# A change to a kernel

A Trainium2 kernel in raw Bass. Each change is traced through the code before it is run; then its result is given, and at the end why.

## The inputs

From the reference program:

~~~python
D_MODEL = 1024
BATCH = 1
SEQ = 256
DEPTH = 1
MIX_WIDTH = 256
CONV_K = 3
GMLP_GROUPS = 4
GMLP_CHUNK = 128
HEAD_DIM = 64
SB_HEADS = MIX_WIDTH // HEAD_DIM
FOX_HEADS = MIX_WIDTH // HEAD_DIM
Q_BLOCK = 128
N_BRANCH = 4
FFN_HIDDEN = -(-8 * D_MODEL // (3 * 256)) * 256
EPS = 1e-6
IN_SPLIT_SIZES = (MIX_WIDTH, MIX_WIDTH, MIX_WIDTH, 2 * MIX_WIDTH, MIX_WIDTH, MIX_WIDTH, MIX_WIDTH,
                  MIX_WIDTH, MIX_WIDTH, MIX_WIDTH, FOX_HEADS, N_BRANCH * D_MODEL)
N_IN = sum(IN_SPLIT_SIZES)
GRID_W = 64
CTX_LEN = 256
N_HEADS = 8
HEAD_DIM_2 = D_MODEL // 16
QK_W = N_HEADS * 2 * HEAD_DIM_2
V_W = N_HEADS * 2 * HEAD_DIM_2
ATTN_SCALE = HEAD_DIM_2 ** -0.5
ROT_FREQS = HEAD_DIM_2 // 4
ROPE_BASE = 10000.0
LAMBDA_STD = 0.1
F_GROUPS = 4
F_GROUP_DIM = D_MODEL // 8
F_W = F_GROUPS * F_GROUP_DIM
Q_OFF = 0
K_OFF = Q_OFF + QK_W
V_OFF = K_OFF + QK_W
F_OFF = V_OFF + V_W
GA_OFF = F_OFF + F_W
GF_OFF = GA_OFF + D_MODEL
PROJ_W = GF_OFF + D_MODEL
N_GROUPS = 4
def setup_inputs(seed=0):
    out = dict(first_inputs(seed))
    for name, value in second_inputs(seed + 1).items():
        if name != "x":
            out[name + "_2"] = value
    return out
def setup_inputs(seed=0):
    import zlib
    import numpy as np
    out = dict(_drawn_inputs(seed))
    spreads = {}
    factors = {'gmlp_ln_g': 5.027,
     'gmlp_ln_b': 8.0,
     'fox_q_norm_g': 7.164,
     'fox_k_norm_g': 6.886,
     'b_mod_2': 3.91,
     'norm1_g_2': 8.0,
     'norm2_g_2': 7.775,
     'lam_q1_2': 64.0,
     'lam_k1_2': 64.0,
     'lam_q2_2': 6.037,
     'lam_k2_2': 5.57,
     'subln_g_2': 8.0,
     'b_router_group_2': 8.0,
     'b_router_expert_2': 8.0,
     'final_g_2': 8.15}
    for name, (base, spread) in spreads.items():
        noise = np.random.default_rng([zlib.crc32(name.encode()), seed]).standard_normal(out[name].shape)
        drawn = base * np.exp(spread * noise) if base else spread * noise
        out[name] = __import__('jax').numpy.asarray(drawn.astype(out[name].dtype))
    for name, factor in factors.items():
        out[name] = (out[name] * factor).astype(out[name].dtype)
    return out
~~~

## The kernel

This version passes the check below. Parts that the changes do not touch are left out, as marked.

~~~python
from contextlib import ExitStack
import numpy as np
import concourse.bass as bass
from concourse import mybir
F32 = mybir.dt.float32
F32R = mybir.dt.float32r
ALU = mybir.AluOpType
ACT = mybir.ActivationFunctionType
AX = mybir.AxisListType
P = 128
D = 1024
SEQ = 256
KT = D // P
TT = SEQ // P
# ... lines 15 to 17 left out
FFN_GROUPS = -(-FFN // 512)
HEADS1 = 4
# ... lines 20 to 25 stand in the diff
COL = 512
SLOT = 4 * COL
RING = 4
# ... lines 29 to 34 left out
def shape_tables():
    i = np.arange(P)
    parts = {}
# ... lines 38 to 41 left out
    strict = (i[:, None] < i[None, :]) * 1.0
# ... lines 43 to 61 left out
    parts["dft_tok"] = dft.reshape(TT, P, 2 * SEQ).transpose(1, 0, 2).reshape(P, -1)
    w = 2 * np.pi * np.outer(i, i) / P
# ... lines 64 to 75 stand in the diff
    ROWS[_name] = (sum(n for _, n in ROWS.values()), _n)
N_ROWS = sum(n for _, n in ROWS.values())
def plan_chunks(a):
    def cols(w, start, n=COL):
        return w[:, start:start + n].rearrange("(k p) n -> p k n", p=P)
# ... lines 81 to 107 left out
    gate, up, down = (a[f"w_exp_{n}_2"][0] for n in ("gate", "up", "down"))
# ... lines 109 to 115 left out
def plan_units(chunks):
    pieces, units, of_chunk = [], [], []
    for c, (name, src) in enumerate(chunks):
        _, ks, n = src.shape
        split = not name.startswith("mod")
        per_piece = 4 if n <= COL else 2
        per_unit = per_piece // 2 if split else per_piece
        maker = None if not split else "dve" if name in ("ffn_g", "ffn_u", "ffn_o", "eg", "eu", "ed") else "pool"
        of_chunk.append([])
        for k0 in range(0, ks, per_piece):
            kn = min(per_piece, ks - k0)
            pieces.append(dict(chunk=c, k0=k0, ks=kn, n=n, units=[]))
# ... lines 128 to 134 stand in the diff
            unit["split"] = counts["split"]
            unit["lo"] = counts[unit["maker"]]
# ... lines 137 to 142 left out
def block_pair_kernel(nc, a, out):
    chunks = plan_chunks(a)
    pieces, units, units_of = plan_units(chunks)
    index = {}
# ... lines 147 to 150 left out
    with ctx:
        def sb(name, shape, dt=F32):
            return ctx.enter_context(nc.sbuf_tensor(name, shape, dt))
        sems = {}
        def sem(name):
            if name not in sems:
# ... lines 157 to 163 stand in the diff
        acts = sb("acts", [P, 10240], F32R)
        arena = sb("arena", [P, 19456])
# ... lines 166 to 169 left out
        bs = sb("bs", [P, 2, P])
        bf = sb("bf", [P, HEADS1])
# ... lines 172 to 177 stand in the diff
        PM = ctx.enter_context(nc.psum_tensor("mix_ps", [P, 4, 512], F32))
        def at(start, *dims):
            n = int(np.prod(dims))
            v = arena[:, start:start + n]
            if len(dims) == 1:
                return v
            names = "abcd"[:len(dims)]
            return v.rearrange(f"p ({' '.join(names)}) -> p {' '.join(names)}", **dict(zip(names, dims)))
        def tab(name, *dims):
            s, n = TABLE_AT[name]
            v = tables[:, s:s + n]
            if not dims:
                return v
            names = "abcd"[:len(dims)]
            return v.rearrange(f"p ({' '.join(names)}) -> p {' '.join(names)}", **dict(zip(names, dims)))
# ... lines 193 to 198 left out
        ident = tab("ident")
        ones = tab("ones")
# ... lines 201 to 203 left out
        SQ, SK, SV = at(8712, 2, SEQ), at(9224, 2, SEQ), at(9736, TT, MIX)
# ... lines 205 to 209 left out
        WS, WST = at(16408, 4, P), at(17432, 4, P)
# ... lines 211 to 220 left out
        QT = at(0, KT, SEQ)
        KTT = at(2048, KT, 2 * SEQ)
# ... lines 223 to 225 left out
        FN = at(14336, TT, COL)
        DT = at(15360, 2, 512)
        PP = at(16384, 2, 2, 512)
        RAW = at(16384, 2, 2, SEQ)
        ROT = at(17408, 2, 2, SEQ)
        AA = at(18432, 2, 512)
        CTX = at(14336, TT, D)
        XN2, JUNK2 = at(16384, TT, D), at(18432, D)
        SB = at(0, KT, P)
        G1 = at(1024, D)
        Y = at(2048, TT, D)
        XN3 = at(4096, TT, D)
        G2 = at(6144, D)
        JUNK3 = at(0, D)
        TF2 = at(8192, KT, SEQ)
        ACC = at(2048, TT, D)
# ... lines 242 to 252 stand in the diff
        fs = st[:, 64:160]
        ds = st[:, 160:208]
        ms = st[:, 208:416]
# ... lines 256 to 269 left out
        lo_made = {"dve": sem("lo_by_vector"), "pool": sem("lo_by_gpsimd")}
        def landed_wait(eng, i):
            eng.wait_ge(landed[i % RING], 16 * (i // RING + 1))
        def after(u, n=3):
# ... lines 274 to 282 left out
        def make_lo(eng, u):
            unit = units[u]
            eng.wait_ge(hi_made, unit["split"] + 1)
            eng.tensor_tensor(part(w_lo, u), raw_unit(u), part(w_hi, u), ALU.subtract).then_inc(lo_made[unit["maker"]], 1)
        step = {}
# ... lines 288 to 294 stand in the diff
            return step["ffn"] + (c if c < 2 else 5 + 3 * (c - 2) if c < 7 else 19)
# ... lines 296 to 299 left out
        made = [sem("pair0_made"), sem("pair1_made")]
        freed = [sem("pair0_freed"), sem("pair1_freed")]
        def pair_wait(eng, p, bank):
            eng.wait_ge(made[p % 2], 2 * (p // 2) + 1 + bank)
        def pair_free_wait(eng, p):
            if p >= 2:
                eng.wait_ge(freed[p % 2], 2 * (p // 2))
        def bank(p, b):
            return PG[:, 2 * (p % 2) + b, :]
        TURN = {"x1": 0, "merged": 1, "x2": 2, "ctx": 3, "x3": 4, "heads": 5, "y2": 6, "x4": 7}
        rows_ready, turned = sem("rows_ready"), sem("turned")
# ... lines 311 to 316 stand in the diff
                return made[p % 2], 2 * (p // 2) + 2
            name = chunks[i][0]
            c = index[name].index(i)
# ... lines 320 to 328 stand in the diff
            unit = units[u]
            if "used" in unit:
                return sem("unit_used"), unit["used"] + 1
            if chunks[unit["chunk"]][0] == "branch":
# ... lines 333 to 349 stand in the diff
            sp.wait_ge(sem("out_sent"), 16 * TT)
        @block.gpsimd
        def _(pool):
            def load(dst, src, name, n=16):
                pool.dma_start(dst, src).then_inc(sem(name), n)
# ... lines 355 to 390 left out
            def lo_up_to(u):
                while at_unit[0] <= u:
                    if units[at_unit[0]]["maker"] == "pool":
                        make_lo(pool, at_unit[0])
                    at_unit[0] += 1
# ... lines 396 to 412 left out
            load(BM[0:1, 0, :], a["b_mod_2"][:, 2 * D:3 * D], "late_in")
            load(BM[0:1, 1, :], a["b_mod_2"][:, 5 * D:6 * D], "late_in")
# ... lines 415 to 424 stand in the diff
            mm = nc.tensor.matmul
# ... lines 426 to 437 left out
            def product(c, outs, first=True, final=True):
                for u in units_of[c]:
                    product_unit(u, outs, first, final)
# ... lines 441 to 473 left out
            pe.wait_ge(sem("tables_in"), 16)
# ... lines 475 to 604 left out
            def whole(c):
                held = sorted({units[u]["piece"] for u in units_of[c]})
                for q in held:
                    landed_wait(pe, q)
                return lambda k: raw(held[k // 4])[:, k % 4, :]
# ... lines 610 to 622 left out
            def up(chunk, p, r):
                pair_free_wait(pe, p)
                product(chunk, four_cols(p, r, tiles=chunks[chunk][1].shape[2] // P))
            def down(r, e):
                return lambda t: tokens(None, t, src=hidden_at(r)[:, e % 2])
# ... lines 628 to 710 left out
            for n in range(N + 2):
                if n < N:
                    c, q = n // 4, n % 4
                    p = step["g2"] + c
                    if q == 0:
                        pair_free_wait(pe, p)
                    product_unit(units_of[index["g2"][c]][q], rows(p, lambda t: tokens(1, t)), True, True)
                    scores(n)
                if 1 <= n <= N:
# ... lines 720 to 736 stand in the diff
            pair_free_wait(pe, p + 1)
            product(index["fo"][0], [(bank(p + half, t), "rows", tokens(None, t, src=four), slice(half * COL, (half + 1) * COL), True,
                                      (made[(p + half) % 2], 1)) for half in range(2) for t in range(TT)])
            cols_ready("heads")
            for half in range(2):
                pair_free_wait(pe, step["y"] + 2 + half)
                product(index["ao"][half], rows(step["y"] + 2 + half, lambda t: tokens(0, t)))
            turn("y2", Y)
            cols_ready("y2")
# ... lines 746 to 770 stand in the diff
            chain = [0]
            def link(ins):
                chain[0] += 1
                ins.then_inc(sem("act_chain"), 1)
                act.wait_ge(sem("act_chain"), chain[0])
            at_unit = [0]
            def hi_up_to(u):
                while at_unit[0] <= min(u, len(units) - 1):
                    if units[at_unit[0]]["maker"]:
                        make_hi(act, at_unit[0])
                    at_unit[0] += 1
            def hi_for(name, c=-1):
                hi_up_to(after(units_of[index[name][c]][-1]))
# ... lines 784 to 786 left out
            def norm_squares(name, src, junk):
                j = NORM[name]
                for t in range(TT):
                    A(junk, src[:, t, :], ACT.Square, accum_out=ss[:, 2 * j + t:2 * j + t + 1]).then_inc(squares, 1)
                    act.wait_ge(squares, 2 * j + t + 1)
            def cols(name, r, full, scale=None, shift=None):
                j = TURN[name]
                for k in range(4, KT):
                    if k % 2 == 0:
                        act.wait_ge(turned, 4 * j + k // 2 + 1)
                    src = PM[:, k // 2, (k % 2) * SEQ:(k % 2 + 1) * SEQ]
# ... lines 798 to 801 left out
                    if shift is not None:
# ... lines 803 to 811 stand in the diff
            act.wait_ge(sem("consts_read"), 2)
            A(silu_c[:, :, 0], feats("c_2", 0, 8), ACT.Silu)
            A(silu_c[:, :, 1], feats("c_ctx_2", 0, 8), ACT.Silu).then_inc(sem("silu_c"), 1)
# ... lines 815 to 975 left out
            for c in range(2):
# ... lines 977 to 980 left out
                act.nop().then_inc(freed[p % 2], 2)
            cols("heads", 0, TF2)
# ... lines 983 to 989 stand in the diff
                act.wait_ge(sem("g2_rows"), c + 1)
# ... lines 991 to 1012 stand in the diff
        def _(dve):
            V_ = nc.vector
            chain = [0]
            def link(ins):
                chain[0] += 1
                ins.then_inc(sem("vec_chain"), 1)
                dve.wait_ge(sem("vec_chain"), chain[0])
# ... lines 1020 to 1036 left out
            def lo_up_to(u):
                while at_unit[0] <= min(u, len(units) - 1):
                    if units[at_unit[0]]["maker"] == "dve":
                        make_lo(dve, at_unit[0])
                    at_unit[0] += 1
            def lo_for(name, c=-1):
                lo_up_to(after(units_of[index[name][c]][-1]))
# ... lines 1044 to 1046 left out
            def cols(name, r, full, scale=None, shift=None):
                j = TURN[name]
                for k in range(4):
                    if k % 2 == 0:
                        dve.wait_ge(turned, 4 * j + k // 2 + 1)
                    src = PM[:, k // 2, (k % 2) * SEQ:(k % 2 + 1) * SEQ]
                    if scale is None:
                        ins = V_.tensor_copy(full[:, k, :], src)
                    elif shift is None:
# ... lines 1056 to 1061 stand in the diff
                dve.wait_ge(cols_act, j + 1)
                V_.tensor_tensor(place[:, r, 1, 4:KT, :], full[:, 4:KT, :], place[:, r, 0, 4:KT, :], ALU.subtract).then_inc(cols_dve, 1)
# ... lines 1064 to 1079 left out
            dve.wait_ge(sem("tables_in"), 16)
# ... lines 1081 to 1143 left out
            V_.tensor_tensor(T3, T3, tab("strict").unsqueeze(1).to_broadcast([P, 4, 384]), ALU.mult).then_inc(sem("stick_l"), 1)
# ... lines 1145 to 1208 left out
            for half in range(2):
                p = step["out1"] + half
                for t in range(TT):
# ... lines 1212 to 1215 left out
                    V_.nop().then_inc(freed[p % 2], 1)
            lo_for("out1")
            norm_rows("x2", x, XN, True)
# ... lines 1219 to 1224 stand in the diff
                    V_.tensor_tensor(buf[:, 2 * b:2 * b + 2, :], buf[:, 2 * b:2 * b + 2, :],
                                     bank(p, b).rearrange("p (j q) -> p j q", j=2), ALU.mult).then_inc(freed[p % 2], 1 if tiles == 4 else 2)
                dve.wait_ge(freed[p % 2], 2 * (p // 2 + 1))
                split(dst[:, 0, 0:tiles, :], dst[:, 1, 0:tiles, :], buf[:, 0:tiles, :], done)
# ... lines 1229 to 1328 left out
            for half in range(2):
                p = step["out2"] + half
                for t in range(TT):
# ... lines 1332 to 1334 left out
                    V_.tensor_tensor(tmp, G1[:, half * COL:(half + 1) * COL], bank(p, t), ALU.mult).then_inc(freed[p % 2], 1)
                    dve.wait_ge(freed[p % 2], 2 * (p // 2) + t + 1)
# ... lines 1337 to 1343 stand in the diff
                             ALU.add).then_inc(sem("logits_read"), 1)
            dve.wait_ge(sem("logits_read"), 1)
            lg, le = L[:, :, 0:4], L[:, :, 4:20]
            rev = tab("rev").unsqueeze(1).to_broadcast([P, TT, 4])
# ... lines 1348 to 1351 left out
            def first_max(src, top, hot, tmp):
                link(V_.tensor_reduce(top, src, AX.X, ALU.max))
                link(V_.tensor_tensor(hot, src, spread(top), ALU.is_equal))
                link(V_.tensor_tensor(hot, hot, rev, ALU.mult))
                link(V_.tensor_reduce(tmp, hot, AX.X, ALU.max))
# ... lines 1357 to 1363 stand in the diff
                                      ghot[:, t, :].unsqueeze(2).to_broadcast([P, 4, 4]), ALU.mult))
# ... lines 1365 to 1386 left out
            gates = ms[:, 176:208].rearrange("p (t g e) -> p t g e", t=TT, g=4)
# ... lines 1388 to 1421 stand in the diff
        "fox_k_norm_g", "fox_forget_b", "w_branch", "w_out", "norm_ffn_g", "w_ffn_in", "w_ffn_out", "c_2", "ctx_2",
# ... lines 1423 to 1438 left out
~~~

## The check

Each version is built for the chip and then run in the instruction-level simulator with its race detector on. The run must end, and the outputs must be finite and agree with the reference within bounds. A version can fail by a data race, a semaphore race, a deadlock, NaN or inf, wrong values, a read of memory that it has not written, or a refusal by the build. The simulator fills memory that was never written with NaN and refuses most reads of bytes that still belong to an earlier tile. The race detector takes semaphore waits and drains, with what follows from them, as order. Queue order serves between TensorE's matmuls and transposes, except in the row-tile case below; on another engine it does not order a compute instruction's write after an earlier compute instruction's read, whatever the distance. It also counts as data races, when nothing orders them, two engines on one PSUM bank and 32-partition quadrant, reads included; two matmuls from different row tiles of one tiling mode into one bank and quadrant; and two Pool instructions in which different Q7 cores both read or both write the same 16 partitions, the cores being counted from each operand's start partition. A wait on an engine's compute instruction covers its earlier compute instructions. Most reads of SBUF or PSUM bytes last written under another tensor's name are refused, padding included.

## Change 1, to the kernel above

~~~diff
--- before.py
+++ after.py
@@ -20,6 +20,9 @@
 HD = 64
 HEADS2 = 8
 NEXP = 16
+PER_GROUP = 4
+GROUPS = NEXP // PER_GROUP
+WINDOWS = GROUPS + 1
 HID = 512
 EPS = 1e-6
 NEG = -1e30
@@ -64,12 +67,14 @@
     parts["dft_cos"] = np.cos(w) / np.sqrt(P)
     parts["dft_nsin"] = -np.sin(w) / np.sqrt(P)
     parts["rev"] = np.tile(np.array([4.0, 3.0, 2.0, 1.0]), (P, 1))
+    parts["slots"] = np.tile(np.arange(WINDOWS * P), (P, 1))
     at, start = {}, 0
     for name, a in parts.items():
         at[name] = (start, a.shape[1])
         start += a.shape[1]
     return np.concatenate(list(parts.values()), 1).astype(np.float32), at
 TABLES, TABLE_AT = shape_tables()
+RESIDENT = TABLE_AT["slots"][0]
 ROWS = {}
 for _name, _n in (("norm_mix_g", 8), ("norm_ffn_g", 8), ("norm1_g_2", 8), ("norm2_g_2", 8), ("c_2", 8),
                   ("c_ctx_2", 8), ("b_mod_2", 48), ("w_conv", 6)):
@@ -128,7 +133,8 @@
             for k in range(k0, k0 + kn, per_unit):
                 pieces[-1]["units"].append(len(units))
                 of_chunk[c].append(len(units))
-                units.append(dict(piece=len(pieces) - 1, chunk=c, k0=k, ks=min(per_unit, k0 + kn - k), n=n, maker=maker))
+                maker_of = "pool" if name in ("eg", "eu", "ed") and len(of_chunk[c]) == 2 else maker
+                units.append(dict(piece=len(pieces) - 1, chunk=c, k0=k, ks=min(per_unit, k0 + kn - k), n=n, maker=maker_of))
     counts = dict(split=0, dve=0, pool=0, used=0)
     for u, unit in enumerate(units):
         if unit["maker"]:
@@ -157,7 +163,7 @@
                 sems[name] = ctx.enter_context(nc.semaphore(name))
             return sems[name]
         ring = sb("ring", [P, RING * SLOT])
-        tables = sb("tables_sb", [P, TABLES.shape[1]])
+        tables = sb("tables_sb", [P, RESIDENT])
         x = sb("x_sb", [P, TT, D])
         w_hi = sb("w_hi", [P, UNITS * UNIT], F32R)
         w_lo = sb("w_lo", [P, UNITS * UNIT], F32R)
@@ -172,6 +178,7 @@
         rb = sb("rb", [P, 20])
         modT = sb("modT", [P, 4, KT, 2])
         silu_c = sb("silu_c", [P, KT, 2])
+        crowded = sb("crowded", [1, 1], mybir.dt.int32)
         half_root = sb("half_root", [P, 16])
         st = sb("st", [P, 416])
         PG = ctx.enter_context(nc.psum_tensor("gemm_ps", [P, 4, 512], F32))
@@ -242,11 +249,24 @@
         BM = at(16384, 2, D)
         FINAL = at(18432, D)
         wr = at(7168, KT, 20)
-        SL = at(10240, 2, 4, SEQ)
+        IOTA = at(7328, WINDOWS * P)
+        ACCG = at(8192, 2, D)
+        SL = at(10240, 2, COL)
+        HROW = at(11264, 2, COL)
+        PICK = at(12288, TT, WINDOWS * P)
+        PICK_T = at(13568, WINDOWS, SEQ)
+        XF = at(14848, KT, P)
+        SLOT_GATES = at(15872, WINDOWS, NEXP)
+        rank = at(15952, TT, 4)
+        place_of = at(15960, 8)
+        XO = at(0, KT, P)
+        HO = at(1024, 4, P)
         place = acts[:, 0:8192].rearrange("p (r h k q) -> p r h k q", r=2, h=2, k=KT)
         four = acts[:, 8192:10240].rearrange("p (h k q) -> p h k q", h=2, k=4)
         def hidden_at(r):
             return acts[:, 4096 * r:4096 * (r + 1)].rearrange("p (b h k q) -> p b h k q", b=2, h=2, k=4)
+        win_T = acts[:, 0:4096].rearrange("p (b h k q) -> p b h k q", b=2, h=2, k=KT)
+        hs = acts[:, 4096:6144].rearrange("p (b h k q) -> p b h k q", b=2, h=2, k=4)
         ss = st[:, 0:16]
         rs = st[:, 16:32]
         gm = st[:, 32:64]
@@ -288,7 +308,7 @@
         n_steps = 0
         for name, n in (("in", 6), ("gate", 8), ("branch", 8), ("out1", 2), ("ffn", 20),
                         ("q", 2), ("k", 4), ("v", 4), ("f", 1), ("g2", 4), ("mod_g1", 2),
-                        ("y", 4), ("out2", 2), ("mod_g2", 2), ("exp", 2 * NEXP)):
+                        ("y", 4), ("out2", 2), ("mod_g2", 2), ("exp", NEXP)):
             step[name] = n_steps
             n_steps += n
         def mod_step(c):
@@ -311,6 +331,23 @@
         cols_dve, cols_act = sem("cols_by_vector"), sem("cols_by_scalar")
         NORM = {"x1": 0, "x2": 1, "ctx": 2, "x3": 3, "x4": 4, "last": 5}
         squares = sem("squares")
+        SIDE = {}
+        for g in range(GROUPS):
+            e = PER_GROUP * g
+            if g >= 1:
+                SIDE[e, "down"] = ("scatter", g - 1, 0)
+                SIDE[e + 1, "up"] = ("scatter", g - 1, 1)
+                SIDE[e + 1, "down"] = ("scatter", g - 1, 2)
+                SIDE[e + 2, "up"] = ("scatter", g - 1, 3)
+            if g + 1 < GROUPS:
+                SIDE[e + 1, "gate"] = ("gather", g + 1, 0)
+                SIDE[e + 2, "down"] = ("gather", g + 1, 1)
+        side_order = [("gather", 0, 0), ("gather", 0, 1)]
+        side_order += [SIDE[e, at_] for e in range(NEXP) for at_ in ("up", "gate", "down") if (e, at_) in SIDE]
+        side_at = {job: j for j, job in enumerate(side_order)}
+        side_made, side_read = sem("side_made"), sem("side_read")
+        def gathers_before(g, half):
+            return 2 * g + half
         block = ctx.enter_context(nc.Block())
         def last_product(i):
             def of_step(p):
@@ -320,9 +357,12 @@
             if name == "ffn_o":
                 return sem("ffn_made"), c + 1
             if name == "ed":
-                return sem("expert_made"), 4 * (c + 1)
+                return sem("expert_made"), 2 * (c + 1)
+            if name in ("eg", "eu"):
+                p = step["exp"] + c
+                return made[p % 2], 2 * (p // 2) + (1 if name == "eg" else 2)
             steps = {"branch": step["branch"] + 4 * c + 3, "k": step["k"] + 2 * c + 1, "v": step["v"] + 2 * c + 1,
-                     "fo": step["y"] + 1, "ao": step["y"] + 2 + c, "eg": step["exp"] + 2 * c, "eu": step["exp"] + 2 * c + 1}
+                     "fo": step["y"] + 1, "ao": step["y"] + 2 + c}
             of = {"ffn_g": gate_step, "ffn_u": up_step, "mod_T": mod_step}
             return of_step(of[name](c) if name in of else steps[name] if name in steps else step[name] + c)
         def unit_done(u):
@@ -333,17 +373,32 @@
                 p = step["branch"] + 4 * index["branch"].index(unit["chunk"]) + unit["k0"] // 2
                 return made[p % 2], 2 * (p // 2) + 2
             return last_product(unit["chunk"])
+        def whole_chunk(half, k=KT):
+            v = ring[:, half * KT * COL:(half + 1) * KT * COL]
+            return v.rearrange("p (k n) -> p k n", k=k)
         @block.sync
         def _(sp):
             for i, q in enumerate(pieces):
                 if i >= RING:
-                    u = pieces[i - RING]["units"][-1]
-                    if units[u]["maker"]:
-                        sp.wait_ge(lo_made[units[u]["maker"]], units[u]["lo"] + 1)
-                    else:
-                        sp.wait_ge(*last_product(units[u]["chunk"]))
+                    for u in pieces[i - RING]["units"]:
+                        if units[u]["maker"]:
+                            sp.wait_ge(lo_made[units[u]["maker"]], units[u]["lo"] + 1)
+                        else:
+                            sp.wait_ge(*last_product(units[u]["chunk"]))
                 src = chunks[q["chunk"]][1][:, q["k0"]:q["k0"] + q["ks"], :]
                 sp.dma_start(raw(i), src).then_inc(landed[i % RING], 16)
+            sp.wait_ge(sem("crowded_ready"), 1)
+            again = sp.value_load(crowded[0:1, 0:1], min_val=0, max_val=1)
+            with sp.If(again == 1):
+                for maker in lo_made:
+                    sp.wait_ge(lo_made[maker], 1 + max(unit["lo"] for unit in units if unit["maker"] == maker))
+                for e in range(NEXP):
+                    if e >= 1:
+                        sp.wait_ge(sem("rest_down"), e)
+                    sp.dma_start(whole_chunk(0), chunks[index["eg"][e]][1]).then_inc(sem("rest_in"), 16)
+                    sp.dma_start(whole_chunk(1), chunks[index["eu"][e]][1]).then_inc(sem("rest_in"), 16)
+                    sp.wait_ge(sem("rest_up"), e + 1)
+                    sp.dma_start(whole_chunk(0, 4), chunks[index["ed"][e]][1]).then_inc(sem("rest_in"), 16)
             for t in range(TT):
                 sp.wait_ge(sem("out_ready"), t + 1)
                 sp.dma_start(out[0, t * P:(t + 1) * P, :], XN3[:, t, :]).then_inc(sem("out_sent"), 16)
@@ -415,10 +470,12 @@
             load(FINAL, a["final_g_2"].rearrange("(o n) -> o n", o=1).partition_broadcast(P), "late_in")
             load(wr[:, :, 0:4], a["w_router_group_2"][0].rearrange("(k p) n -> p k n", p=P), "late_in")
             load(wr[:, :, 4:20], a["w_router_expert_2"][0].rearrange("(k p) n -> p k n", p=P), "late_in")
+            load(IOTA, a["tables"][:, RESIDENT:RESIDENT + WINDOWS * P], "late_in")
             lo_up_to(units_of[index["fo"][0]][-1])
             root(ds[:, 32:48])
             lo_up_to(end_of("out2"))
             norm_roots("x4")
+            lo_up_to(len(units) - 1)
             norm_roots("last")
         @block.tensor
         def _(pe):
@@ -720,17 +777,19 @@
                     probs_turn(n - 1)
                 if n >= 2:
                     heads_out(n - 2)
-            def mod_rows(name, which):
-                for c in range(2):
-                    p = step[name] + c
+            def mod_rows(name, which, c, k0=0, k1=KT):
+                p = step[name] + c
+                if k0 == 0:
                     pair_free_wait(pe, p)
-                    w = whole(index[name][c])
-                    for k in range(KT):
-                        mm(bank(p, 0), SB[:, k, :], w(k), start=(k == 0), stop=False)
-                    pe.wait_ge(sem("late_in"), 80)
+                w = whole(index[name][c])
+                for k in range(k0, k1):
+                    mm(bank(p, 0), SB[:, k, :], w(k), start=(k == 0), stop=False)
+                if k1 == KT:
+                    pe.wait_ge(sem("late_in"), 96)
                     mm(bank(p, 0), ones[0:1, :], BM[0:1, which, c * COL:(c + 1) * COL], start=False, stop=True).then_inc(made[p % 2], 2)
             pe.wait_ge(sem("sb_ready"), 1)
-            mod_rows("mod_g1", 0)
+            for c in range(2):
+                mod_rows("mod_g1", 0, c)
             turn("heads", O)
             p = step["y"]
             pair_free_wait(pe, p)
@@ -746,25 +805,134 @@
             for half in range(2):
                 pair_free_wait(pe, step["out2"] + half)
                 product(index["out2"][half], rows(step["out2"] + half, lambda t: tokens(1, t)))
-            mod_rows("mod_g2", 1)
+            mod_rows("mod_g2", 1, 0)
             turn("x4", XN3)
             cols_ready("x4")
+            pe.wait_ge(cols_act, TURN["x4"] + 1)
             for t in range(TT):
                 for k in range(KT):
                     last = mm(PM[:, 0, t * 20:(t + 1) * 20], TF2[:, k, t * P:(t + 1) * P], wr[:, k, :], start=(k == 0), stop=(k == KT - 1))
             last.then_inc(sem("logits"), 1)
-            up(index["eg"][0], step["exp"], 0)
+            mod_rows("mod_g2", 1, 1, 0, KT // 2)
+            pe.wait_ge(sem("group_hot"), 1)
+            before = tab("strict")[:, 0:P]
+            hot0, hot1 = ms[:, 44:48], ms[:, 48:52]
+            mm(PM[:, 1, 0:4], before, hot0, start=True, stop=True)
+            mm(PM[:, 1, 4:8], ones, hot0, start=True, stop=False)
+            mm(PM[:, 1, 4:8], before, hot1, start=False, stop=True)
+            mm(PM[:, 1, 8:12], ones, hot0, start=True, stop=False)
+            mm(PM[:, 1, 8:12], ones, hot1, start=False, stop=True).then_inc(sem("ranks"), 1)
+            mod_rows("mod_g2", 1, 1, KT // 2, KT)
+            def side(job):
+                kind, g, part_ = job
+                j = side_at[job]
+                if j >= 1:
+                    pe.wait_ge(side_read, j)
+                if kind == "gather":
+                    for i in range(4):
+                        k = 4 * part_ + i
+                        for t in range(TT):
+                            last = mm(PM[:, 3, i * P:(i + 1) * P], XN3[:, t, k * P:(k + 1) * P], PICK[:, t, g * P:(g + 1) * P],
+                                      start=(t == 0), stop=(t == TT - 1))
+                else:
+                    pe.wait_ge(sem("added"), 2 * PER_GROUP * (g + 1))
+                    t, half = part_ // 2, part_ % 2
+                    last = mm(PM[:, 3, :], PICK_T[:, g, t * P:(t + 1) * P], ACCG[:, g % 2, half * COL:(half + 1) * COL], start=True, stop=True)
+                last.then_inc(side_made, 1)
+            pe.wait_ge(sem("picked"), 1)
+            side(("gather", 0, 0))
+            side(("gather", 0, 1))
+            def turned_window(w):
+                return PM[:, w // 2, (w % 2) * SEQ:(w % 2 + 1) * SEQ]
+            for w in range(WINDOWS):
+                for t in range(TT):
+                    nc.tensor.transpose(turned_window(w)[:, t * P:(t + 1) * P], PICK[:, t, w * P:(w + 1) * P], ident)
+            def group_operand(g):
+                return lambda h, k: win_T[:, g % 2, h, k, :]
+            def gate_product(e, units_=None):
+                p = step["exp"] + e
+                outs = [(bank(p, 0), "rows", group_operand(e // PER_GROUP), slice(0, COL), True, (made[p % 2], 1))]
+                for u in units_of[index["eg"][e]][units_ or slice(None)]:
+                    product_unit(u, outs, True, True)
+            def side_after(e, point):
+                if (e, point) in SIDE:
+                    side(SIDE[e, point])
+            pe.wait_ge(sem("xs_ready"), 2)
+            pair_free_wait(pe, step["exp"])
+            gate_product(0)
+            pe.wait_ge(sem("gates_ready"), 1)
+            for w in range(WINDOWS):
+                for t in range(TT):
+                    last = mm(PM[:, 2, SEQ + w * NEXP:SEQ + (w + 1) * NEXP], PICK[:, t, w * P:(w + 1) * P],
+                              ms[:, 176 + t * NEXP:176 + (t + 1) * NEXP], start=(t == 0), stop=(t == TT - 1))
+            last.then_inc(sem("windows_turned"), 1)
             for e in range(NEXP):
-                up(index["eu"][e], step["exp"] + 2 * e + 1, 0)
+                p = step["exp"] + e
+                product(index["eu"][e], [(bank(p, 1), "rows", group_operand(e // PER_GROUP), slice(0, COL), True, (made[p % 2], 1))])
+                side_after(e, "up")
                 if e + 1 < NEXP:
-                    up(index["eg"][e + 1], step["exp"] + 2 * e + 2, 0)
+                    if (e + 1) % PER_GROUP == 0:
+                        pe.wait_ge(sem("xs_ready"), 2 * ((e + 1) // PER_GROUP + 1))
+                    pair_free_wait(pe, p + 1)
+                    gate_product(e + 1, slice(0, 2))
+                if e == 0:
+                    pe.wait_ge(sem("windows_read"), 1)
+                else:
+                    pe.wait_ge(sem("hidden"), e)
+                pe.wait_ge(sem("hidden_rows"), e + 1)
+                for k in range(4):
+                    last = nc.tensor.transpose(PM[:, 2, k * P:(k + 1) * P], HROW[:, e % 2, k * P:(k + 1) * P], ident)
+                last.then_inc(sem("hidden_turned"), 1)
+                if e + 1 < NEXP:
+                    gate_product(e + 1, slice(2, 4))
+                side_after(e, "gate")
                 pe.wait_ge(sem("hidden"), e + 1)
-                if e == 0:
-                    pe.wait_ge(sem("logits_read"), 1)
-                else:
-                    pe.wait_ge(sem("added"), 4 * e)
-                product(index["ed"][e], [(PM[:, 2 * t + half, :], "rows", down(1, e)(t), slice(half * COL, (half + 1) * COL), True,
-                                          (sem("expert_made"), 1)) for t in range(TT) for half in range(2)])
+                if e >= 1:
+                    pe.wait_ge(sem("added"), 2 * e)
+                product(index["ed"][e], [(PM[:, half, :], "rows", lambda h, k: hs[:, e % 2, h, k, :], slice(half * COL, (half + 1) * COL), True,
+                                          (sem("expert_made"), 1)) for half in range(2)])
+                side_after(e, "down")
+            pe.wait_ge(sem("added"), 2 * NEXP)
+            pe.wait_ge(side_read, len(side_order))
+            g = GROUPS - 1
+            for q in range(4):
+                t, half = q // 2, q % 2
+                mm(PM[:, q, :], PICK_T[:, g, t * P:(t + 1) * P], ACCG[:, g % 2, half * COL:(half + 1) * COL], start=True, stop=True).then_inc(sem("last_sums"), 1)
+            pe.wait_ge(sem("crowded_ready"), 1)
+            again = pe.value_load(crowded[0:1, 0:1], min_val=0, max_val=1)
+            with pe.If(again == 1):
+                for p in (step["exp"] + NEXP - 2, step["exp"] + NEXP - 1):
+                    pe.wait_ge(freed[p % 2], 2 * (p // 2 + 1))
+                w = WINDOWS - 1
+                for k in range(KT):
+                    for t in range(TT):
+                        last = mm(PG[:, k // 4, (k % 4) * P:(k % 4 + 1) * P], XN3[:, t, k * P:(k + 1) * P], PICK[:, t, w * P:(w + 1) * P],
+                                  start=(t == 0), stop=(t == TT - 1))
+                last.then_inc(sem("rest_made"), 1)
+                pe.wait_ge(sem("rest_cols"), 1)
+                for e in range(NEXP):
+                    for b in range(2):
+                        pe.wait_ge(sem("rest_in"), 48 * e + 32)
+                        for k in range(KT):
+                            last = mm(PG[:, b, :], XO[:, k, :], whole_chunk(b)[:, k, :], start=(k == 0), stop=(k == KT - 1))
+                    last.then_inc(sem("rest_up"), 1)
+                    pe.wait_ge(sem("rest_hidden"), e + 1)
+                    for k in range(4):
+                        last = nc.tensor.transpose(PM[:, 2, k * P:(k + 1) * P], HROW[:, 0, k * P:(k + 1) * P], ident)
+                    last.then_inc(sem("rest_turned"), 1)
+                    pe.wait_ge(sem("rest_hidden_T"), e + 1)
+                    pe.wait_ge(sem("rest_in"), 48 * (e + 1))
+                    if e >= 1:
+                        pe.wait_ge(sem("rest_added"), e)
+                    for half in range(2):
+                        for k in range(4):
+                            last = mm(PM[:, half, :], HO[:, k, :], whole_chunk(0, 4)[:, k, half * COL:(half + 1) * COL], start=(k == 0), stop=(k == 3))
+                    last.then_inc(sem("rest_down"), 1)
+                pe.wait_ge(sem("rest_added"), NEXP)
+                for q in range(4):
+                    t, half = q // 2, q % 2
+                    last = mm(PG[:, q, :], PICK_T[:, w, t * P:(t + 1) * P], ACCG[:, 0, half * COL:(half + 1) * COL], start=True, stop=True)
+                last.then_inc(sem("rest_sums"), 1)
         @block.scalar
         def _(act):
             A = nc.scalar.activation
@@ -803,9 +971,12 @@
                         kw["bias"] = shift(k)
                         fn = ACT.Identity
                     link(A(full[:, k, :], src, fn, **kw))
-                A(place[:, r, 0, 4:KT, :], full[:, 4:KT, :], ACT.Copy).then_inc(cols_act, 1)
+                if r is None:
+                    act.nop().then_inc(cols_act, 1)
+                else:
+                    A(place[:, r, 0, 4:KT, :], full[:, 4:KT, :], ACT.Copy).then_inc(cols_act, 1)
             act.dma_start(x[:, :, :], a["x"][0].rearrange("(t p) d -> p t d", p=P)).then_inc(sem("x_in"), 16)
-            act.dma_start(tables[:, :], a["tables"]).then_inc(sem("tables_in"), 16)
+            act.dma_start(tables[:, :], a["tables"][:, 0:RESIDENT]).then_inc(sem("tables_in"), 16)
             act.wait_ge(sem("x_in"), 16)
             norm_squares("x1", x, JUNK)
             hi_up_to(3)
@@ -983,7 +1154,7 @@
             hi_for("ao", 1)
             cols("y2", 1, TF2)
             hi_for("out2", 1)
-            for c in range(2):
+            def second_gate(c):
                 p = step["mod_g2"] + c
                 pair_wait(act, p, 1)
                 A(G2[:, c * COL:(c + 1) * COL], bank(p, 0), ACT.Copy).then_inc(sem("g2_rows"), 1)
@@ -991,22 +1162,64 @@
                 act.nop().then_inc(freed[p % 2], 2)
             act.wait_ge(sem("x_3"), 4)
             norm_squares("x4", x, JUNK3)
-            cols("x4", 0, TF2, scale=lambda k: modT[:, 3, k, 0:1], shift=lambda k: modT[:, 2, k, 0:1])
+            second_gate(0)
+            cols("x4", None, TF2, scale=lambda k: modT[:, 3, k, 0:1], shift=lambda k: modT[:, 2, k, 0:1])
+            hi_up_to(units_of[index["eg"][0]][-1])
+            def side(job):
+                kind, g, half = job
+                if kind == "scatter":
+                    return
+                n = gathers_before(g, half)
+                if n >= 2:
+                    act.wait_ge(sem("xs_ready"), n - 1)
+                if g >= 2:
+                    p = step["exp"] + PER_GROUP * (g - 1) - 1
+                    pair_wait(act, p, 1)
+                act.wait_ge(side_made, side_at[job] + 1)
+                for i in range(4):
+                    k = 4 * half + i
+                    ins = A(XF[:, k, :], PM[:, 3, i * P:(i + 1) * P], ACT.Identity, scale=modT[:, 3, k, 0:1], bias=modT[:, 2, k, 0:1])
+                    if i < 3:
+                        link(ins)
+                ins.then_inc(side_read, 1)
+                act.wait_ge(side_read, side_at[job] + 1)
+                A(win_T[:, g % 2, 0, 4 * half:4 * half + 4, :], XF[:, 4 * half:4 * half + 4, :], ACT.Copy).then_inc(sem("xs_hi"), 1)
+            def side_after(e, point):
+                if (e, point) in SIDE:
+                    side(SIDE[e, point])
             act.wait_ge(sem("route_d"), 1)
             A(ms[:, 80:88], ms[:, 72:80], ACT.Exp).then_inc(sem("route_e"), 1)
+            second_gate(1)
+            side(("gather", 0, 0))
+            side(("gather", 0, 1))
+            hi_for("eg", 0)
             act.wait_ge(sem("route_r"), 1)
             A(ms[:, 130:132], ms[:, 128:130], ACT.Exp).then_inc(sem("route_e"), 1)
             for e in range(NEXP):
-                p = step["exp"] + 2 * e
-                hi_for("eg", e)
+                p = step["exp"] + e
+                pair_wait(act, p, 0)
                 if e >= 2:
-                    act.wait_ge(sem("hidden"), e - 1)
-                for b in range(2):
-                    pair_wait(act, p, b)
-                    A(SL[:, e % 2, 2 * b:2 * b + 2, :], bank(p, b), ACT.Silu).then_inc(sem("exp_silu"), 1)
-                    act.wait_ge(sem("exp_silu"), 2 * e + b + 1)
-                    act.nop().then_inc(freed[p % 2], 1)
-            hi_up_to(len(units))
+                    act.wait_ge(sem("hidden_rows"), e - 1)
+                A(SL[:, e % 2, :], bank(p, 0), ACT.Silu).then_inc(sem("exp_silu"), 1)
+                act.wait_ge(sem("exp_silu"), e + 1)
+                act.nop().then_inc(freed[p % 2], 1)
+                hi_for("eu", e)
+                side_after(e, "up")
+                act.wait_ge(sem("hidden_turned"), e + 1)
+                if e >= 2:
+                    act.wait_ge(sem("expert_made"), 2 * (e - 1))
+                A(hs[:, e % 2, 0, :, :], PM[:, 2, :].rearrange("p (k q) -> p k q", k=4), ACT.Copy).then_inc(sem("hidden_hi"), 1)
+                if e + 1 < NEXP:
+                    hi_for("eg", e + 1)
+                side_after(e, "gate")
+                hi_for("ed", e)
+                side_after(e, "down")
+            act.wait_ge(sem("crowded_ready"), 1)
+            again = act.value_load(crowded[0:1, 0:1], min_val=0, max_val=1)
+            with act.If(again == 1):
+                for e in range(NEXP):
+                    act.wait_ge(sem("rest_up"), e + 1)
+                    A(SL[:, 0, :], PG[:, 0, :], ACT.Silu).then_inc(sem("rest_silu"), 1)
             act.wait_ge(sem("x_4"), 2)
             norm_squares("last", x, JUNK3)
         @block.vector
@@ -1056,6 +1269,9 @@
                         ins = V_.tensor_scalar(full[:, k, :], src, scale(k), None, ALU.mult)
                     else:
                         ins = V_.tensor_scalar(full[:, k, :], src, scale(k), shift(k), ALU.mult, ALU.add)
+                if r is None:
+                    ins.then_inc(cols_dve, 2)
+                    return
                 link(ins)
                 link(V_.tensor_copy(place[:, r, 0, 0:4, :], full[:, 0:4, :]))
                 V_.tensor_tensor(place[:, r, 1, 0:4, :], full[:, 0:4, :], place[:, r, 0, 0:4, :], ALU.subtract).then_inc(cols_dve, 1)
@@ -1219,6 +1435,12 @@
             for c in range(2):
                 modulation(c)
             cols("x2", 1, TF, scale=lambda k: feat("norm_ffn_g", k))
+            def first_gather():
+                lo_up_to(units_of[index["eg"][0]][-1])
+                for half in range(2):
+                    dve.wait_ge(sem("xs_hi"), half + 1)
+                    V_.tensor_tensor(win_T[:, 0, 1, 4 * half:4 * half + 4, :], XF[:, 4 * half:4 * half + 4, :], win_T[:, 0, 0, 4 * half:4 * half + 4, :],
+                                     ALU.subtract).then_inc(sem("xs_ready"), 1)
             def hidden(p, buf, dst, tiles, done):
                 for b in range(tiles // 2):
                     pair_wait(dve, p, b)
@@ -1337,7 +1559,7 @@
                     V_.tensor_tensor(xs, xs, tmp, ALU.add).then_inc(sem("x_3"), 1)
                     dve.wait_ge(sem("x_3"), 2 * half + t + 1)
             norm_rows("x4", x, XN3, True)
-            cols("x4", 0, TF2, scale=lambda k: modT[:, 3, k, 0:1], shift=lambda k: modT[:, 2, k, 0:1])
+            cols("x4", None, TF2, scale=lambda k: modT[:, 3, k, 0:1], shift=lambda k: modT[:, 2, k, 0:1])
             dve.wait_ge(sem("logits"), 1)
             L = ms[:, 0:40].rearrange("p (t n) -> p t n", t=TT)
             V_.tensor_tensor(L, PM[:, 0, 0:40].rearrange("p (t n) -> p t n", t=TT), rb[:, :].unsqueeze(1).to_broadcast([P, TT, 20]),
@@ -1357,7 +1579,31 @@
                 link(V_.tensor_tensor(hot, hot, spread(tmp), ALU.is_equal))
             gmax, ghot, t1 = small(40, 1), small(44, 4), small(42, 1)
             first_max(lg, gmax, ghot, t1)
+            V_.nop().then_inc(sem("group_hot"), 1)
             V_.tensor_tensor(small(72, 4), lg, spread(gmax), ALU.subtract).then_inc(sem("route_d"), 1)
+            first, late, flag = place_of[:, 0:2], place_of[:, 2:4], place_of[:, 4:5]
+            order, slot = place_of[:, 5:7], st[:, 48:50]
+            link(V_.tensor_tensor(rank, ghot, rev, ALU.mult))
+            link(V_.tensor_reduce(first, rank, AX.X, ALU.add))
+            link(V_.tensor_scalar(first, first, -P, GROUPS * P, ALU.mult, ALU.add))
+            dve.wait_ge(sem("ranks"), 1)
+            link(V_.tensor_tensor(rank, PM[:, 1, 0:8].rearrange("p (t g) -> p t g", t=TT), ghot, ALU.mult))
+            link(V_.tensor_reduce(order, rank, AX.X, ALU.add))
+            link(V_.tensor_scalar(late, order, P, None, ALU.is_ge))
+            link(V_.tensor_tensor(slot, first, order, ALU.add))
+            link(V_.tensor_scalar(first, first, -1.0, (GROUPS - 1) * P, ALU.mult, ALU.add))
+            link(V_.tensor_tensor(first, first, late, ALU.mult))
+            link(V_.tensor_tensor(slot, slot, first, ALU.add))
+            dve.wait_ge(sem("late_in"), 96)
+            for t in range(TT):
+                ins = V_.tensor_scalar(PICK[:, t, :], IOTA, slot[:, t:t + 1], None, ALU.is_equal)
+                if t < TT - 1:
+                    link(ins)
+            ins.then_inc(sem("picked"), 1)
+            link(V_.tensor_reduce(flag, PM[:, 1, 8:12], AX.X, ALU.max))
+            link(V_.tensor_scalar(flag, flag, P, None, ALU.is_gt))
+            V_.tensor_copy(crowded[0:1, 0:1], flag[0:1, :]).then_inc(sem("crowded_ready"), 1)
+            first_gather()
             prod = ms[:, 144:176].rearrange("p (t g e) -> p t g e", t=TT, g=4)
             for t in range(TT):
                 link(V_.tensor_tensor(prod[:, t], le[:, t, :].rearrange("p (g e) -> p g e", g=4),
@@ -1388,34 +1634,105 @@
             for t in range(TT):
                 link(V_.tensor_tensor(gates[:, t], ghot[:, t, :].unsqueeze(2).to_broadcast([P, 4, 4]),
                                       h1[:, t, :].unsqueeze(1).to_broadcast([P, 4, 4]), ALU.mult))
-            def add_expert(e):
-                for t in range(TT):
-                    g = ms[:, 176 + t * NEXP + e:177 + t * NEXP + e]
-                    for half in range(2):
-                        n = 4 * e + 2 * t + half
-                        dve.wait_ge(sem("expert_made"), n + 1)
-                        acc = ACC[:, t, half * COL:(half + 1) * COL]
-                        if e >= 1:
-                            dve.wait_ge(sem("added"), n - 3)
-                        if e == 0:
-                            V_.tensor_scalar(acc, PM[:, 2 * t + half, :], g, None, ALU.mult).then_inc(sem("added"), 1)
+            V_.nop().then_inc(sem("gates_ready"), 1)
+            def side(job):
+                kind, g, q = job
+                j = side_at[job]
+                if kind == "gather":
+                    n = gathers_before(g, q)
+                    dve.wait_ge(sem("xs_hi"), n + 1)
+                    V_.tensor_tensor(win_T[:, g % 2, 1, 4 * q:4 * q + 4, :], XF[:, 4 * q:4 * q + 4, :], win_T[:, g % 2, 0, 4 * q:4 * q + 4, :],
+                                     ALU.subtract).then_inc(sem("xs_ready"), 1)
+                    return
+                dve.wait_ge(side_made, j + 1)
+                to_tokens(g, q, PM[:, 3, :]).then_inc(side_read, 1)
+            def to_tokens(g, q, src):
+                t, half = q // 2, q % 2
+                acc = ACC[:, t, half * COL:(half + 1) * COL]
+                if g == 0:
+                    return V_.tensor_copy(acc, src)
+                if g < GROUPS:
+                    dve.wait_ge(side_read, side_at["scatter", g - 1, q] + 1)
+                return V_.tensor_tensor(acc, acc, src, ALU.add)
+            def side_after(e, point):
+                if (e, point) in SIDE:
+                    side(SIDE[e, point])
+            def add_expert(acc_rows, e, window, waits, done):
+                gate = SLOT_GATES[:, window, e:e + 1]
+                for half in range(2):
+                    waits(half)
+                    acc = acc_rows[:, half * COL:(half + 1) * COL]
+                    if e % PER_GROUP == 0 and window < GROUPS or e == 0:
+                        ins = V_.tensor_scalar(acc, PM[:, half, :], gate, None, ALU.mult)
+                    else:
+                        ins = V_.scalar_tensor_tensor(acc, PM[:, half, :], gate, acc, ALU.mult, ALU.add)
+                    done(ins, half)
+            dve.wait_ge(sem("windows_turned"), 1)
+            link(V_.tensor_copy(PICK_T[:, 0:4, :].rearrange("p (b w) q -> p b (w q)", b=2), PM[:, 0:2, :]))
+            link(V_.tensor_copy(PICK_T[:, 4, :], PM[:, 2, 0:SEQ]))
+            link(V_.tensor_copy(SLOT_GATES.rearrange("p w e -> p (w e)"), PM[:, 2, SEQ:SEQ + WINDOWS * NEXP]))
+            V_.nop().then_inc(sem("windows_read"), 1)
+            for e in range(NEXP):
+                p = step["exp"] + e
+                lo_for("eu", e)
+                dve.wait_ge(sem("exp_silu"), e + 1)
+                pair_wait(dve, p, 1)
+                if e >= 2:
+                    dve.wait_ge(sem("hidden_turned"), e - 1)
+                V_.tensor_tensor(HROW[:, e % 2, :], SL[:, e % 2, :], bank(p, 1), ALU.mult).then_inc(sem("hidden_rows"), 1)
+                dve.wait_ge(sem("hidden_rows"), e + 1)
+                V_.nop().then_inc(freed[p % 2], 1)
+                side_after(e, "up")
+                dve.wait_ge(sem("hidden_hi"), e + 1)
+                V_.tensor_tensor(hs[:, e % 2, 1, :, :], PM[:, 2, :].rearrange("p (k q) -> p k q", k=4), hs[:, e % 2, 0, :, :],
+                                 ALU.subtract).then_inc(sem("hidden"), 1)
+                if e + 1 < NEXP:
+                    lo_for("eg", e + 1)
+                side_after(e, "gate")
+                lo_for("ed", e)
+                def waits(half):
+                    dve.wait_ge(sem("expert_made"), 2 * e + half + 1)
+                    if e >= 1:
+                        dve.wait_ge(sem("added"), 2 * e + half - 1)
+                add_expert(ACCG[:, e // PER_GROUP % 2, :], e, e // PER_GROUP, waits, lambda ins, half: ins.then_inc(sem("added"), 1))
+                side_after(e, "down")
+            for q in range(4):
+                dve.wait_ge(sem("last_sums"), q + 1)
+                link(to_tokens(GROUPS - 1, q, PM[:, q, :]))
+            dve.wait_ge(sem("crowded_ready"), 1)
+            again = dve.value_load(crowded[0:1, 0:1], min_val=0, max_val=1)
+            with dve.If(again == 1):
+                dve.wait_ge(sem("rest_made"), 1)
+                for k in range(KT):
+                    ins = V_.tensor_scalar(XO[:, k, :], PG[:, k // 4, (k % 4) * P:(k % 4 + 1) * P],
+                                           modT[:, 3, k, 0:1], modT[:, 2, k, 0:1], ALU.mult, ALU.add)
+                    if k < KT - 1:
+                        link(ins)
+                ins.then_inc(sem("rest_cols"), 1)
+                for e in range(NEXP):
+                    dve.wait_ge(sem("rest_silu"), e + 1)
+                    V_.tensor_tensor(HROW[:, 0, :], SL[:, 0, :], PG[:, 1, :], ALU.mult).then_inc(sem("rest_hidden"), 1)
+                    dve.wait_ge(sem("rest_turned"), e + 1)
+                    V_.tensor_copy(HO, PM[:, 2, :].rearrange("p (k q) -> p k q", k=4)).then_inc(sem("rest_hidden_T"), 1)
+                    dve.wait_ge(sem("rest_down"), e + 1)
+                    def rest_done(ins, half):
+                        if half == 0:
+                            link(ins)
                         else:
-                            V_.scalar_tensor_tensor(acc, PM[:, 2 * t + half, :], g, acc, ALU.mult, ALU.add).then_inc(sem("added"), 1)
-            for e in range(NEXP):
-                lo_for("eu", e)
-                dve.wait_ge(sem("exp_silu"), 2 * e + 2)
-                if e >= 2:
-                    dve.wait_ge(sem("expert_made"), 4 * (e - 1))
-                hidden(step["exp"] + 2 * e + 1, SL[:, e % 2], hidden_at(1)[:, e % 2], 4, "hidden")
-                lo_for("ed", e)
-                add_expert(e)
-            dve.wait_ge(sem("added"), 4 * NEXP)
+                            ins.then_inc(sem("rest_added"), 1)
+                            dve.wait_ge(sem("rest_added"), e + 1)
+                    add_expert(ACCG[:, 0, :], e, WINDOWS - 1, lambda half: None, rest_done)
+                dve.wait_ge(sem("rest_sums"), 1)
+                for q in range(4):
+                    V_.tensor_tensor(ACC[:, q // 2, (q % 2) * COL:(q % 2 + 1) * COL], ACC[:, q // 2, (q % 2) * COL:(q % 2 + 1) * COL],
+                                     PG[:, q, :], ALU.add).then_inc(sem("rest_out"), 1)
+                dve.wait_ge(sem("rest_out"), 4)
             dve.wait_ge(sem("g2_rows"), 2)
             for t in range(TT):
                 link(V_.tensor_tensor(ACC[:, t, :], ACC[:, t, :], G2, ALU.mult))
                 V_.tensor_tensor(x[:, t, :], x[:, t, :], ACC[:, t, :], ALU.add).then_inc(sem("x_4"), 1)
             norm_rows("last", x, XN3, False)
-            dve.wait_ge(sem("late_in"), 80)
+            dve.wait_ge(sem("late_in"), 96)
             for t in range(TT):
                 V_.tensor_tensor(XN3[:, t, :], XN3[:, t, :], FINAL, ALU.mult).then_inc(sem("out_ready"), 1)
 _INS = ["x", "norm_mix_g", "w_in", "w_conv", "w_spatial", "b_spatial", "gmlp_ln_g", "gmlp_ln_b", "fox_q_norm_g",
~~~

### Trace

1. Hunks in order.
   - Constants GROUPS=4 and WINDOWS=5, and a last table "slots". RESIDENT crops `tables`.
   - `maker_of`: one unit per expert chunk moves to "pool".
   - `crowded` is added as int32 [1,1].
   - Arena views: IOTA, ACCG, SL, HROW, PICK, PICK_T, XF, SLOT_GATES, rank, place_of, XO, HO. In acts: win_T and hs.
   - "exp" becomes 16 steps. SIDE tables, side_made and side_read are added.
   - sync: waits on every unit of the freed piece, plus an If branch.
   - Pool: IOTA load (late_in reaches 96) and lo_up_to to the end.
   - PE: mod_rows split by chunk and by k; ranks, gathers, window transposes, expert loop, last sums, If branch.
   - Act: `second_gate(c)` replaces a loop over c and is moved; gathers and a new expert loop.
   - DVE: rank and pick code, crowded, a new expert loop, scatter, If branch.

2. Tables. "slots" is added last, so RESIDENT is its start and the earlier columns keep their offsets. IOTA loads `a["tables"][:, RESIDENT:RESIDENT + 640]` from DRAM. The late_in waits on PE and DVE both rise from 80 to 96, one more load of 16. The counts agree.

3. Arena extents, in fp32 columns.
   - wr 7168–7328, IOTA 7328–7968, ACCG 8192–10240 (over TF2), SL 10240–11264, HROW 11264–12288.
   - PICK 12288–13568, PICK_T 13568–14848, XF 14848–15872, SLOT_GATES 15872–15952, rank to 15960, place_of to 15968. BM starts at 16384.
   - The new views used together do not overlap one another. XO 0–1024 and HO 1024–1536 lie over SB and G1, and serve only in the If branch.
   - ACCG over TF2: TF2 is last read by the logits matmuls. ACCG is first written after `expert_made`, which is later on PE. That is ordered.

4. Is the sync change safe? Piece i now waits for lo of every unit of piece i−4, needed because two makers share a chunk. For a mod piece the maker is None and it waits on last_product. mod_g2 chunk 1 holds its pieces until its second half. The first expert pieces can occupy the other two slots, so the gate's first units can proceed. No cycle shows.

5. The moved Act code. Before, the loop `for c in range(2)` with `pair_wait(act, p, 1)` on both mod_g2 chunks preceded `norm_squares("x4", x, JUNK3)`. Now the order is `act.wait_ge(sem("x_3"), 4)`, `norm_squares("x4", x, JUNK3)`, then `second_gate(0)`. The removed order is the wait for both mod_g2 products. What did it protect? `SB = at(0, KT, P)` covers columns 0 to 8·128 = 1024, and `JUNK3 = at(0, D)` covers 0 to 1024. They are the same bytes. SB is the stationary operand of `mm(bank(p, 0), SB[:, k, :], w(k), ...)`.

6. Chunk 0 by hand. PE issues out2 half 0, out2 half 1, then `mod_rows("mod_g2", 1, 0)`, whose eight matmuls read SB.
   - Act's only remaining gate is x_3 ≥ 4. DVE posts it after consuming out2 half 1. That orders Act after the out2 matmuls, which precede the mod_g2 matmuls on PE. Nothing orders Act after the latter.
   - In the other direction, PE before chunk 0 waits through pair_free_wait on the step two earlier (out2 half 0) and on landed, and on late_in only before the last matmul, which does not read SB. None follows Act's Square.
   - So Act's write of 0–1024 and PE's reads of SB are unordered. This is a data race on SBUF, whatever the timing.

7. Chunk 1. `mod_rows("mod_g2", 1, 1, 0, KT // 2)` comes after `pe.wait_ge(cols_act, TURN["x4"] + 1)`. Act posts that after its norm_squares, so this read is ordered after the overwrite. SB then holds squares of x, not the modulation operand. G2 columns 512–1023 would be wrong. No printed line rewrites SB between. This is a value fault on every schedule, behind the race.

8. The rank code. PE writes bank 1 of PM columns 0–12 after group_hot. DVE reads 0:8 after `ranks`, and builds PICK. `picked` is posted by the last is_equal. Only after that comes `V_.tensor_reduce(flag, PM[:, 1, 8:12], ...)`. Is that read closed before bank 1 is reused?
   - PE waits picked, does gather (0,0) in bank 3, then gather (0,1) after side_read ≥ 1, which Act posts.
   - Then `turned_window(w)` for w = 2, 3 writes `PM[:, 1, ...]`. No wait on crowded_ready or any later DVE increment stands before it. Act's side_read hangs on route_d, which DVE posts before picked, and on side_made.
   - So the flag read and these transposes are unordered on the same bank, in all four quadrants. The Trainium skill's PSUM page says two engines on one bank and quadrant collide and are not arbitrated. This is a second race, and the transposes could also overwrite columns 8–12.

9. Remaining places, briefly.
   - The logits write to bank 0 follows cols_ready and the added cols_act wait, so Act's reads of banks 2–3 are done.
   - PICK_T is read into SBUF by DVE from banks 0–2. PE waits windows_read before its hidden transposes in bank 2 at e = 0, so that closes.
   - The SL double buffer: e ≥ 2 waits hidden_rows ≥ e−1, which covers the reader of e−2.
   - HROW: e ≥ 2 waits hidden_turned ≥ e−1, which covers e−2.
   - hs: e ≥ 2 waits expert_made ≥ 2(e−1), which covers both halves of e−2.
   - The down product at e ≥ 1 waits added ≥ 2e before banks 0–1. These close.

10. Weighing. Two unordered pairs stand: Act's JUNK3 write against PE's SB read at mod_g2 chunk 0, and PE's window transposes against DVE's flag read in PSUM bank 1. The first is met first and needs no particular timing for a detector that takes only semaphore waits and drains, with what follows from them, as order between engines. The wrong values from chunk 1 come behind it. No hang was found on the way there. The forecast is that the run is stopped by a data race.

Verdict before the run: it fails with a data race (chance of passing: 3 in 100).

### Result

The version failed with a data race.

~~~text
RaceCondition: Single-core race (core 0)
WRITE(arena) without proper synchronization with prior op READ(arena) which is PE instruction #4099, but this WRITE is only synchronized with PE instructions through #4098.
Prior Instruction I-5972 :  PE Matmult wait:S[landed0]>=512 out=[dt.float32@gemm_ps_set+1024:[[2048, 128], [1, 512]]] in=[dt.float32@ring_set+6144:[[8192, 128], [1, 512]], dt.float32@arena_set:[[19456, 128], [1, 128]]] start_tensor_calc=True stop_tensor_calc=False tile_size=(128, 128) tile_position=(0, 0) 
Current Instruction I-9539 : ACT Activation wait:S[x_3]>=4 out=[dt.float32@arena_set:[[19456, 128], [1, 1024]], dt.float32@st_set+8:[[416, 128], [1, 1]]] in=[dt.float32@x_sb_set:[[2048, 128], [1, 1024]], 0, 1, 0] func=ActivationFunctionType.Square  update:S[squares]++1
  F
~~~

## Trying a fix

Steps 5 to 7 found this: the prior instruction, PE #4099, reads arena columns 0–127 (SB) for mod_g2; the current Act Square writes 0–1023 behind x_3 ≥ 4, synchronized only through #4098. The repair needs dead scratch, which G1 provides. Step 8's flag read is mended too.

~~~diff
--- before.py
+++ after.py
@@ -1162,5 +1162,5 @@
                 act.nop().then_inc(freed[p % 2], 2)
             act.wait_ge(sem("x_3"), 4)
-            norm_squares("x4", x, JUNK3)
+            norm_squares("x4", x, G1)
             second_gate(0)
             cols("x4", None, TF2, scale=lambda k: modT[:, 3, k, 0:1], shift=lambda k: modT[:, 2, k, 0:1])
@@ -1590,4 +1590,5 @@
             link(V_.tensor_tensor(rank, PM[:, 1, 0:8].rearrange("p (t g) -> p t g", t=TT), ghot, ALU.mult))
             link(V_.tensor_reduce(order, rank, AX.X, ALU.add))
+            link(V_.tensor_reduce(flag, PM[:, 1, 8:12], AX.X, ALU.max))
             link(V_.tensor_scalar(late, order, P, None, ALU.is_ge))
             link(V_.tensor_tensor(slot, first, order, ALU.add))
@@ -1601,5 +1602,4 @@
                     link(ins)
             ins.then_inc(sem("picked"), 1)
-            link(V_.tensor_reduce(flag, PM[:, 1, 8:12], AX.X, ALU.max))
             link(V_.tensor_scalar(flag, flag, P, None, ALU.is_gt))
             V_.tensor_copy(crowded[0:1, 0:1], flag[0:1, :]).then_inc(sem("crowded_ready"), 1)
~~~

G1 holds columns 1024–2047. Its last printed reads precede x_3 reaching 4, so the squares leave SB intact for both halves of chunk 1. The flag reduction now ends before picked, which PE awaits before transposing into bank 1. No semaphore count or space total changes. Left-out users of G1's bytes, or a further fault in the large expert rewrite that this race hid, remain the risk; the traced waits make a pass more likely than not. Chance of passing: 70 in 100.

The patched version deadlocked.

~~~text
DeadlockException: Deadlock detected!
simulate(): machine quiescent with 16 timeline(s) still parked — deadlock:
  Core 0: DVE waits for an instruction of its own.
  The program has branches, so an instruction said to be still to come may never run.
  Core 0: DVE is stuck at I-12236 (TensorTensor, kernel.py:1733): vec_chain (Sem229) is 215 and must be >= 238.
~~~

### A second try, on top of the first

The race on SB is gone; a deadlock that it hid now shows. DVE is stuck at a TensorTensor, I-12236, because vec_chain is 215 and must be at least 238. link counts at build time in chain[0], also inside `with dve.If(again == 1):`. There it is called KT - 1 = 7 times for XO and once per expert in rest_done, 16 times: 23 in all, exactly 238 - 215. With the branch not taken, those increments never come, while the count asked of the next link after it, likely in the ACC by G2 lines, includes them. The change's two link(ins) calls in the branch set it off. A repair can keep the branch out of the shared count yet keep its order when taken, so a semaphore used only there serves. The PE, Act and sync branches call no link.

~~~diff
--- before.py
+++ after.py
@@ -1708,5 +1708,6 @@
                                            modT[:, 3, k, 0:1], modT[:, 2, k, 0:1], ALU.mult, ALU.add)
                     if k < KT - 1:
-                        link(ins)
+                        ins.then_inc(sem("rest_chain"), 1)
+                        dve.wait_ge(sem("rest_chain"), k + 1)
                 ins.then_inc(sem("rest_cols"), 1)
                 for e in range(NEXP):
@@ -1718,5 +1719,6 @@
                     def rest_done(ins, half):
                         if half == 0:
-                            link(ins)
+                            ins.then_inc(sem("rest_chain"), 1)
+                            dve.wait_ge(sem("rest_chain"), KT + e)
                         else:
                             ins.then_inc(sem("rest_added"), 1)
~~~

Outside the branch vec_chain now counts only instructions that always run. Inside, rest_chain climbs to 7 over XO and then to KT + e for each expert, so a taken branch keeps its order. One more semaphore is used. All the other rest_ semaphores are waited on only inside branches. The run had likely reached the last gated sum, so little remains hidden except a late race or wrong values, and a pass is likely. Chance of passing: 86 in 100.

The patched version passed the check.

The run confirms that the patched version completes with right values; it was not run on a chip. The patch cures the race and the deadlock without undoing any part of the change. The vec_chain shortfall shows that the DVE branch was skipped, so its body, `rest_chain` included, was not exercised on these inputs. No run tested the moved `flag` reduce alone. The second try calls the place of the next `link` likely; the printed lines settle it, for the product of ACC and G2 holds the first `link` after the branch.

## Why change 1 failed

A write must be ordered after an earlier read of the same bytes by another engine; the race message states this. Before the change, `pair_wait(act, p, 1)` on both mod_g2 chunks stood ahead of the Square, so every SB read was done.

A chip would be harmed too. Chunk 1's matmuls wait for `cols_act`, posted after the Square, and so read squares in place of SB's operand whatever the timing. The Trainium skill's overview also calls unsynchronised access to the same memory a real hazard.

The second fault has its own rule: a count kept while the program is built must not include increments from a branch that may be skipped, if code after the branch waits for that count and the path that skips the branch does not make the same increments.

The trace in hindsight. Steps 5 and 6 decided it. The first result settles the race of step 6; step 7's wrong values were not run, but follow from the printed lines.

Step 8's second race, the flag read of PM bank 1 against the window transposes, was not reached in the failing version. The patched version does not have it: the `flag` reduce now precedes `picked`.

The trace missed one fault, which the second run showed: the `link` calls inside `dve.If(again == 1)` raise the build-time count even when the branch is skipped. Step 1 lists that branch, but no step follows its semaphore counts past its end.

Step 4's clearing of the ring rests partly on left-out lines.

To carry over. When a change moves a scratch write ahead of a wait on another engine's product, list that product's operands and check whether the scratch view aliases one of them. When it adds a runtime branch, check that no count waited on after the branch includes increments made only inside it.
